# A change to a kernel

A Trainium2 kernel in Tile. Each change is traced through the code before it is run; then its result is given, and at the end why.

## The inputs

From the reference program:

~~~python
D_MODEL = 2048
BATCH = 1
SEQ = 256
DEPTH = 1
DEC_BATCH = 8
DEC_SEQ = 8
PAST_LEN = 1024
PAGE_SIZE = 128
RW_HEADS = 12
RW_HEAD_DIM = 64
RW_WIDTH = RW_HEADS * RW_HEAD_DIM
RW_DECAY_RANK = 64
RW_A_RANK = 64
RW_GATE_RANK = 128
RW_PROJ = 3 * RW_WIDTH + RW_DECAY_RANK + RW_A_RANK + RW_GATE_RANK
RW_GN_EPS = 6.4e-4
SWA_Q_HEADS = 12
SWA_KV_HEADS = 4
SWA_GROUP = SWA_Q_HEADS // SWA_KV_HEADS
SWA_HEAD_DIM = 64
SWA_Q_WIDTH = SWA_Q_HEADS * SWA_HEAD_DIM
SWA_KV_WIDTH = SWA_KV_HEADS * SWA_HEAD_DIM
WINDOW = 128
MEM_TOKENS = 256
MEM_HEADS = 4
MEM_HEAD_DIM = 128
MEM_WIDTH = MEM_HEADS * MEM_HEAD_DIM
N_BRANCH = 3
P_IN = RW_PROJ + SWA_Q_WIDTH + 2 * SWA_KV_WIDTH + MEM_WIDTH + N_BRANCH * D_MODEL
D_FF = 5632
CONV_W = 3
NORM_EPS = 1e-6
kernel_name = 'hybrid_rwkv7_swa_sink_mem_convglu_step'
~~~

The reference program's inputs, by name, type and shape:

~~~text
x_prompt: float32 [1, 256, 2048]
x_sample: float32 [8, 8, 2048]
cache_swa_k: float32 [8, 128, 4, 64]
cache_swa_v: float32 [8, 128, 4, 64]
cache_mem_k: float32 [8, 256, 4, 128]
cache_mem_v: float32 [8, 256, 4, 128]
state_rwkv_shift: float32 [8, 2560]
state_rwkv_wkv: float32 [8, 12, 64, 64]
state_ffn_conv: float32 [8, 2, 5632]
mem_prompt: float32 [1, 256, 2048]
g_pre_mix: float32 [2048]
w_in: float32 [2048, 10496]
mu_rwkv: float32 [2560]
w_decay_up: float32 [64, 768]
w0_decay: float32 [768]
w_a_up: float32 [64, 768]
a0: float32 [768]
w_gate_up: float32 [128, 768]
k_k: float32 [768]
k_a: float32 [768]
r_k: float32 [12, 64]
ln_x_w: float32 [768]
ln_x_b: float32 [768]
swa_sinks: float32 [12]
g_mem: float32 [2048]
w_mem_kv: float32 [2048, 1024]
w_br_rwkv: float32 [768, 2048]
w_br_swa: float32 [768, 2048]
w_br_mem: float32 [512, 2048]
w_o: float32 [2048, 2048]
g_post_mix: float32 [2048]
g_pre_ffn: float32 [2048]
w_ffn_up: float32 [2048, 11264]
conv_w: float32 [3, 5632]
conv_b: float32 [5632]
w_ffn_down: float32 [5632, 2048]
g_post_ffn: float32 [2048]
~~~

## The kernel

This version passes the check below. Parts that the changes do not touch are left out, as marked.

~~~python
from collections import deque
from contextlib import ExitStack
import math
import concourse.bass as bass
import concourse.tile as tile
from concourse import mybir
from concourse._compat import with_exitstack
F32 = mybir.dt.float32
F32R = mybir.dt.float32r
AF = mybir.ActivationFunctionType
ALU = mybir.AluOpType
AX = mybir.AxisListType
PSUM = bass.MemoryType.PSUM
T = 320
TP = 256
TS = 64
C2 = 0.5 * math.exp(-0.5)
NEG = -1.0e30
WPRI = 2000
FILL = (3, 2, 3, 2, 2, 2)
MANUAL = {mybir.EngineType.PE}
MAN2 = {mybir.EngineType.PE, mybir.EngineType.Activation, mybir.EngineType.DVE, mybir.EngineType.Pool}
LA_DMA, LA_SPLIT = 4, 2
HOP = 1.2
HV = (0, 1) * 8
TAIL = ((0, 1, 0), (11, 1, 1), (1, 2, 0), (3, 2, 0), (12, 1, 1), (5, 2, 0), (13, 1, 1), (7, 2, 0), (14, 1, 1), (9, 2, 0), (15, 1, 1))
E0 = 9.0
KKN, TRN_V, PRE = 3.2, 3.6, 4.8
NRM = (4, 3, 2)
UPQ = 7
RST = 2.5
SLV = 2.4
NI_LAT = 6.0
BLK_LAT = 6.0
IT_LAT = 8.0
SOFT = 3.5
SSOFT = 6.0
TRN = 2.0
O_MQ, O_LORA, O_RW, O_G0, O_K, O_V, O_Q, O_G1, O_G2 = 0, 4, 6, 24, 40, 42, 44, 50, 66
CONST_COLS = dict(ident=128, bones=128, ones=1, rmask=320, tmask=64, tmask_s=64, smask=4)
PARAM_COLS = dict(g_pre=16, g_mem=16, g_post_mix=16, g_pre_ffn=16, g_post_ffn=16, mu=20, w0=6, a0=6,
                  kk=6, ka=6, rk=6, lnw=6, lnb=6, cw0=44, cw1=44, cw2=44, cb=44)
def _offsets(cols):
    out, o = {}, 0
    for n, c in cols.items():
        out[n] = slice(o, o + c)
        o += c
    return out, o
COFF, NCONST = _offsets(CONST_COLS)
POFF, NPARAM = _offsets(PARAM_COLS)
@with_exitstack
def tile_hybrid_step(ctx: ExitStack, tc: tile.TileContext, i, o):
    nc = tc.nc
    V, A, G, PE = nc.vector, nc.scalar, nc.gpsimd, nc.tensor
    const = ctx.enter_context(tc.tile_pool(name="const", bufs=1, side="left"))
    wraw = ctx.enter_context(tc.tile_pool(name="wraw", bufs=3, side="left"))
    whl = ctx.enter_context(tc.tile_pool(name="whl", bufs=3, side="left"))
    bigs = ctx.enter_context(ExitStack())
    big = bigs.enter_context(tc.tile_pool(name="big", bufs=2, space=PSUM))
    cst = const.tile([128, NCONST], F32, name="cst")
    prm = const.tile([128, NPARAM], F32, name="prm")
    C = {n: cst[:, s] for n, s in COFF.items()}
    P = {n: prm[:, s] for n, s in POFF.items()}
    def col(name, j=0):
        s = POFF[name]
        return prm[:, s.start + j:s.start + j + 1]
    wpri = [1]
    def wchunk(src, n, raw=None, pin=False, hl=None):
        with tc.high_priority(offset=wpri[0]):
            if raw is None:
                raw = wraw.tile([128, 1024], F32, tag="raw", name="raw")[:, :n]
# ... lines 72 to 74 left out
            if hl is None:
                h = whl.tile([128, 1024], F32R, tag="wh", name="wh")[:, :n]
                l = whl.tile([128, 1024], F32R, tag="wl", name="wl")[:, :n]
# ... lines 78 to 82 left out
    def mm3(ps, h, l, xh, xl, start, stop):
        PE.matmul(ps, h, xh, start=start, stop=False)
        PE.matmul(ps, h, xl, start=False, stop=False)
        PE.matmul(ps, l, xh, start=False, stop=stop)
    def linear(src, nk, xs, n=T):
        nonlocal big
        ps = big.tile([128, 512], F32, tag="big", name="bigps")[:, :n]
        k = 0
        while k < nk:
            m = min(8, nk - k)
            h, l = wchunk(src[:, k * 128:(k + m) * 128], m * 128)
            for j in range(m):
                xh, xl = xs(k + j)
                mm3(ps, h[:, j * 128:(j + 1) * 128], l[:, j * 128:(j + 1) * 128], xh, xl, k + j == 0, k + j == nk - 1)
            k += m
        return ps
    mhalf = const.tile([128, 8], F32, name="mhalf")
    G.memset(mhalf, -0.5)
    TB = ((0, 0, 128), (128, 0, 128), (192, 64, 128))
    def rstd(psum, pool, sq, nh, scale=None, add=None, tbs=TB, pin=False, ex=None):
        n = nh * len(tbs)
        pst = psum.tile([128, 512], F32, tag="sm", name="sm")
        rhs = C["ones"][:, 0:1] if nh == 1 else C["bones"][:, 0:128:64]
        sqs = sq if isinstance(sq, (list, tuple)) else [sq]
        for j, (t0, _, _) in enumerate(tbs):
# ... lines 108 to 111 left out
        v = pool.tile([128, 8], F32, tag="rsv", name="rsv")[:, :n]
        V.tensor_scalar(out=v, in0=pst[:, 0:n], scalar1=scale, scalar2=add, op0=ALU.mult, op1=ALU.add)
        r = pool.tile([128, 8], F32, tag="rsr", name="rsr")[:, :n]
# ... lines 115 to 119 left out
    def spread(psum, ex, nh, tbs=TB):
        ps = psum.tile([128, 512], F32, tag="sm", name="sm")
        n = 0
        for j, (_, c0, c1) in enumerate(tbs):
            lhs = ex[:, j:j + 1].to_broadcast([128, 128]) if nh == 1 else ex[:, j, :]
            PE.matmul(ps[:, n:n + c1 - c0], lhs, C["ident"][:, c0:c1], start=True, stop=True)
            n += c1 - c0
        return ps[:, :n]
    def split(h, l, src):
        A.copy(out=h, in_=src)
        V.tensor_sub(out=l, in0=src, in1=h.bitcast(F32))
    nc.sync.dma_start(out=prm, in_=i["param"])
    xst = ctx.enter_context(ExitStack())
    xp = xst.enter_context(tc.tile_pool(name="xp", bufs=1, side="left"))
    XH = xp.tile([128, 16, T], F32R, name="XH")
    XL = xp.tile([128, 16, T], F32R, name="XL")
    ph1 = ctx.enter_context(ExitStack())
    ap = ph1.enter_context(tc.tile_pool(name="ap", bufs=1, side="left"))
    mkT = ap.tile([128, 4, 256], F32, tag="mkT", name="mkT")
    mv = ap.tile([128, 2, 512], F32, tag="mv", name="mv")
    QKV = ap.tile([128, 10, T], F32, tag="QKV", name="QKV")
    MQ = ap.tile([128, 4, T], F32, tag="MQ", name="MQ")
    xs = lambda k: (XH[:, k, :], XL[:, k, :])
    with tc.tile_pool(name="st", bufs=1, side="right") as st, tc.tile_pool(name="st2", bufs=3, side="right") as st2, \
            tc.tile_pool(name="psk", bufs=4, space=PSUM) as pskp, tc.tile_pool(name="smp0", bufs=2, space=PSUM) as smp, \
            tc.manual_schedule(engines=MAN2):
        MH = st.tile([128, 16, 256], F32R, name="MH")
        ML = st.tile([128, 16, 256], F32R, name="ML")
        xf = st.tile([128, 16, T], F32, name="xf")
        macc = st.tile([128, 2, 256], F32, name="macc")
        xacc = st.tile([128, 2, T], F32, name="xacc")
        psk = [pskp.tile([128, 512], F32, tag="psk", name="psk")[:, :256] for _ in range(4)]
        psv = [big.tile([128, 512], F32, tag="big", name="bigps") for _ in range(2)]
        QF = QKV.rearrange("p m t -> p (m t)")
        spare = [QF[:, q * 1024:q * 1024 + 1024] for q in range(3)]
        def load(dst, src):
            tc.keep_in_program_order(nc.sync.dma_start(out=dst, in_=src))
            return dst
        def raw(q):
            return spare[q // 2] if q < 6 and q % 2 else wraw.tile([128, 1024], F32, tag="raw", name="raw")
        def halves(r, n):
            h = whl.tile([128, 1024], F32R, tag="wh", name="wh")[:, :n]
            l = whl.tile([128, 1024], F32R, tag="wl", name="wl")[:, :n]
            A.copy(out=h, in_=r)
            return h, l
        KR = [(0, 1), (1, 1)] + [(k, 2) for k in range(2, 16, 2)]
        nq = [0]
        def kload(k0, kn):
            m2 = load(st2.tile([128, 2, 256], F32, tag="m2", name="m2", bufs=4)[:, :kn], i["memT"][:, k0:k0 + kn, :])
            r = raw(nq[0])[:, :512 * kn]
            nq[0] += 1
            load(r.rearrange("p (m c) -> p m c", m=4), i["wmk"][:, :, 128 * k0:128 * (k0 + kn)].rearrange("m p c -> p m c"))
            return m2, r
        def kprep(k0, kn, m2, r):
# ... lines 174 to 180 left out
            sq = st2.tile([128, 2, 256], F32, tag="msq", name="msq", bufs=2)[:, :kn]
# ... lines 182 to 197 left out
        def xload(g):
            load(xf[:, 4 * g:4 * g + 4, :], i["xT"][:, 4 * g:4 * g + 4, :])
        def xsquare(g):
            sq = st2.tile([128, 4, T], F32, tag="xsq", name="xsq", bufs=2)
            A.activation(out=sq, in_=xf[:, 4 * g:4 * g + 4, :], func=AF.Square)
            if g == 0:
                G.tensor_add(out=xacc, in0=sq[:, 0:2], in1=sq[:, 2:4])
            else:
                V.tensor_add(out=xacc, in0=xacc, in1=sq[:, 0:2])
                V.tensor_add(out=xacc, in0=xacc, in1=sq[:, 2:4])
        def vmm(c, half=(0, 1)):
            h, l = vw[c]
            for j in half:
                k = 2 * c + j
                hh, ll = h[:, j * 512:(j + 1) * 512], l[:, j * 512:(j + 1) * 512]
                for tb in range(2):
                    xh, xl = MH[:, k, tb * 128:(tb + 1) * 128], ML[:, k, tb * 128:(tb + 1) * 128]
                    PE.matmul(psv[tb], xh, hh, start=k == 0, stop=False)
                    PE.matmul(psv[tb], xh, ll, start=False, stop=False)
                    PE.matmul(psv[tb], xl, hh, start=False, stop=k == 15)
        def normed(k):
            t = st2.tile([128, T], F32, tag="xn", name="xn")
            V.scalar_tensor_tensor(out=t, in0=xf[:, k, :], scalar=col("g_pre", k), in1=SX, op0=ALU.mult, op1=ALU.mult)
            A.copy(out=XH[:, k, :], in_=t)
            G.tensor_sub(out=XL[:, k, :], in0=t, in1=XH[:, k, :].bitcast(F32))
# ... lines 223 to 230 left out
        def vload(c):
            vr.append(load(spare[c // 2] if c % 2 and c < 6 else wraw.tile([128, 1024], F32, tag="raw", name="raw"), i["wmv"][c]))
        def vprep(c):
            h, l = halves(vr[c], 1024)
            V.tensor_sub(out=l, in0=vr[c], in1=h.bitcast(F32))
            vw.append((h, l))
# ... lines 237 to 249 left out
        SM = st.tile([128, 256], F32, name="SM")
        SX = st.tile([128, T], F32, name="SX")
        sm = spread(smp, smt, 1, tbs=TB[:2])
# ... lines 253 to 285 left out
    orpool = orp.enter_context(tc.tile_pool(name="orp", bufs=1, side="right"))
    ORH = orpool.tile([128, 6, T], F32R, name="ORH")
    ORL = orpool.tile([128, 6, T], F32R, name="ORL")
    def chunks(ap):
        return ap.rearrange("p (c t) -> p c t", t=32)
    jobs, threads = deque(), []
    clock = [0.0]
    def push(src, nk, xsel, done, ready=None):
        ch = [[src[:, k * 128:min(k + 8, nk) * 128], min(8, nk - k), None, None] for k in range(0, nk, 8)]
        jobs.append(dict(nk=nk, xs=xsel, done=done, ready=ready, ch=ch, k=0, ps=None))
    def prefetch():
# ... lines 297 to 302 left out
        with tc.high_priority(offset=wpri[0]):
            for c in upcoming[:LA_DMA + 1]:
                if c[2] is None:
                    c[2] = wraw.tile([128, 1024], F32, tag="raw", name="raw")[:, :c[1] * 128]
                    nc.sync.dma_start(out=c[2], in_=c[0])
            for c in upcoming[:LA_SPLIT + 1]:
                if c[3] is None:
                    h = whl.tile([128, 1024], F32R, tag="wh", name="wh")[:, :c[1] * 128]
                    l = whl.tile([128, 1024], F32R, tag="wl", name="wl")[:, :c[1] * 128]
# ... lines 312 to 314 left out
    def step():
# ... lines 316 to 321 left out
        if j["ps"] is None:
            j["ps"] = big.tile([128, 512], F32, tag="big", name="bigps")[:, :T]
# ... lines 324 to 332 left out
    def spawn(gen):
        threads.append([gen, clock[0], None])
# ... lines 335 to 356 left out
    with tc.tile_pool(name="rws", bufs=1, side="right") as rws, tc.tile_pool(name="rwp", bufs=2, side="right") as rwp, \
            tc.tile_pool(name="rwm", bufs=2, side="right") as rwm, tc.tile_pool(name="rw1", bufs=1, side="right") as rw1, \
            tc.tile_pool(name="dsc", bufs=2, space=bass.MemoryType.DRAM) as dsc, \
            tc.tile_pool(name="pea", bufs=2, space=PSUM) as pea, tc.tile_pool(name="pch", bufs=2, space=PSUM) as pch, \
            tc.tile_pool(name="pso", bufs=1, space=PSUM) as psop, tc.tile_pool(name="psb", bufs=1, space=PSUM) as psbp, \
            tc.manual_schedule(engines=MANUAL):
        rwt = est.enter_context(tc.tile_pool(name="rwt", bufs=6, side="left"))
        lw = rws.tile([128, 2, 768], F32, name="lw")
        nc.gpsimd.dma_start(out=lw, in_=i["lora"])
        shs = rws.tile([128, 20, 8], F32, name="shs")
        nc.gpsimd.dma_start(out=shs, in_=i["shift"])
        shout = rws.tile([128, 20, 9], F32, name="shout")
        hw = rws.tile([128, 38], F32, name="hw")
# ... lines 370 to 373 left out
        hka = rws.tile([128, 6], F32, name="hka")
        V.tensor_scalar(out=hka, in0=P["ka"], scalar1=0.5, scalar2=None, op0=ALU.mult)
        rcst = rws.tile([128, 448], F32, name="rcst")
        nc.gpsimd.dma_start(out=rcst, in_=i["rinit"])
        E = rcst[:, 0:192].rearrange("p (i t) -> p i t", t=32)
        DI = rcst[:, 192:448].rearrange("p (b i t) -> p b i t", i=8, t=8)
        lora = [rws.tile([128, T], F32, name=f"lora{j}") for j in range(2)]
        its = [rws.tile([128, 5, 64], F32, name=f"IT{j}") for j in range(2)]
        for j in range(2):
            G.memset(its[j], 0.0)
        AB = rws.tile([128, 7, 128], F32, name="AB")
        G.memset(AB, 0.0)
        PTz = rws.tile([128, 2, 64], F32, name="PTz")
        G.memset(PTz, 0.0)
        def tt():
            return rwt.tile([128, T], F32, tag="t", name="rt")
        def tp():
            return rwp.tile([128, T], F32, tag="p", name="rp")
        def shifted(ps, tix, out):
            pad = rwt.tile([128, 332], F32, tag="pad", name="pad", bufs=1)
# ... lines 394 to 404 left out
        def lora_done(j):
            def done(ps):
                shifted(ps, 18 + j, lora[j])
                state[f"lora{j}"] = True
                if j == 0:
                    A.activation(out=lora[0][0:64, :], in_=lora[0][0:64, :], func=AF.Tanh)
                else:
                    A.activation(out=lora[1], in_=lora[1], func=AF.Tanh, scale=0.5)
                    V.tensor_scalar(out=lora[1], in0=lora[1], scalar1=0.5, scalar2=0.5, op0=ALU.mult, op1=ALU.add)
            return done
        rkv = {}
        def rw_done(hp, n, tix):
            def done(ps):
                rkv[hp, n] = rwt.tile([128, T], F32, tag="rkv", name="rkv", bufs=6)
                shifted(ps, tix, rkv[hp, n])
            return done
        def fill_done(dst, j):
            def done(ps):
                A.copy(out=dst[:, j, :], in_=ps)
            return done
        def gate0_done(m):
            def done(ps):
                A.activation(out=state["merged"][m], in_=ps, func=AF.Tanh, scale=0.5)
            return done
        def early(hp):
# ... lines 430 to 432 left out
            psz, psa = (pea.tile([128, 512], F32, tag="sm", name="sm")[:, :T] for _ in range(2))
# ... lines 434 to 439 left out
            L = tt()
# ... lines 441 to 455 left out
            pc = rwm.tile([128, 16], F32, tag="pc", name="pc")
            G.tensor_copy(out=pc[:, 0:8], in_=eL[:, 31:TP:32])
            G.tensor_copy(out=pc[:, 8:16], in_=eL[:, TP + 7:T:8])
            psn = pea.tile([128, 512], F32, tag="sm", name="sm")[:, :T]
# ... lines 460 to 469 left out
            ar = rwm.tile([128, 2, T], F32, tag="ar", name="ar")
            bk = rwt.tile([128, 10, 64], F32, tag="bk", name="bk", bufs=1)
# ... lines 472 to 477 left out
            BT = rwm.tile([128, 10, 128], F32, tag="BT", name="BT")
            AU = rwm.tile([128, 10, 128], F32, tag="AU", name="AU")
            AP = rwm.tile([128, 5, 128], F32, tag="AP", name="AP")
            fss = [slice(64 * h, 64 * h + 64) for h in range(2)]
            def scores(pv, lo, hi):
                for c in range(lo, hi):
                    for fs in fss:
                        PE.matmul(pv[fs, c - lo, :].rearrange("p (x t) -> p x t", x=2), bk[fs, c, :], ar[fs, :, 32 * c:32 * c + 32], start=True, stop=True)
            def masked(pv, lo, hi, mask):
                V.tensor_mul(out=BT[:, lo:hi, 64:128], in0=pv, in1=C[mask].unsqueeze(1).to_broadcast([128, hi - lo, 64]))
            ps1 = pea.tile([128, 512], F32, tag="sm", name="sm").rearrange("p (c t) -> p c t", t=64)
            ps2 = pea.tile([128, 512], F32, tag="sm", name="sm").rearrange("p (c t) -> p c t", t=64)
# ... lines 490 to 493 left out
            sc = dsc.tile([20, 32, 32], F32, tag="sc", name="sc")
            for h in range(2):
                nc.gpsimd.dma_start(out=sc[10 * h:10 * h + 10].rearrange("u j t -> j u t"), in_=BT[64 * h:64 * h + 32, :, 96:128])
            NI = rw1.tile([128, 32, 32], F32, tag="NI", name="NI")
# ... lines 498 to 502 left out
            ps1 = pea.tile([128, 512], F32, tag="sm", name="sm")
            ps2 = pea.tile([128, 512], F32, tag="sm", name="sm")
# ... lines 505 to 507 left out
            def turned(ps, src):
                for g in range(3):
                    w = 128 if g < 2 else 64
                    PE.transpose(ps[0:w, 128 * g:128 * g + 128], src[:, 128 * g:128 * g + w], C["ident"])
# ... lines 512 to 525 left out
            ps1 = pea.tile([128, 512], F32, tag="sm", name="sm")
# ... lines 527 to 533 left out
            ps1 = pea.tile([128, 512], F32, tag="sm", name="sm").rearrange("p (c t) -> p c t", t=64)
# ... lines 535 to 539 left out
            psb = pea.tile([128, 512], F32, tag="sm", name="sm")[:, :T]
            PE.matmul(psb, C["bones"], sr, start=True, stop=True)
            yield lambda: state["or"] >= hp - 1
            bonus = rwm.tile([128, T], F32, tag="bonus", name="bonus")
# ... lines 544 to 546 left out
        def inverse(hp, NI, it):
            yield lambda: state["inv"] == hp
            yield NI_LAT
            R = rw1.tile([128, 6, 32], F32, tag="R", name="R")
            W = rw1.tile([128, 6, 8], F32, tag="W", name="W")
            prod = rw1.tile([128, 576], F32, tag="prod", name="prod")
            NF = NI[0:120].rearrange("p j t -> p (j t)")
# ... lines 554 to 576 left out
            sc2 = dsc.tile([20, 36, 32], F32, tag="sc2", name="sc2")
            nc.gpsimd.dma_start(out=sc2.rearrange("u i t -> (u i) t").rearrange("(p i) t -> p i t", i=6), in_=R[0:120])
            yield lambda: state["late"] >= hp - 1
            IT = its[hp % 2]
# ... lines 581 to 587 left out
        def late(hp, ar, pc, bonus, BT, it, AU, AP):
            yield lambda: state["late"] == hp
            cs = slice(hp * 128, hp * 128 + 128)
            S0 = rw1.tile([128, 8, 64], F32, tag="S0", name="S0")
            nc.gpsimd.dma_start(out=S0, in_=i["wkv"][hp])
            yield lambda: it[0] is not None
            IT = it[0]
            fss = [slice(64 * h, 64 * h + 64) for h in range(2)]
            uss = [slice(64 * h, 64 * h + 32) for h in range(2)]
            def bank():
                return pch.tile([128, 512], F32, tag="sm", name="sm")
            def solve(ps, lo, hi):
                for p in range(lo, hi):
                    for fs in fss:
                        PE.matmul(ps[fs, 128 * (p - lo):128 * (p - lo) + 128], IT[fs, p, :], AP[fs, p, :], start=True, stop=True)
            def solved(ps, lo, hi):
                for q in range(2):
                    for h in range(2):
                        (A.copy if h else V.tensor_copy)(out=AU[uss[h], 2 * lo + q:2 * hi:2, :],
                                                         in_=ps[64 * h + 32 * q:64 * h + 32 * q + 32, 0:128 * (hi - lo)].rearrange("p (c f) -> p c f", f=128))
# ... lines 608 to 621 left out
            UVm = rw1.tile([128, 512], F32, tag="UVm", name="UVm").rearrange("p (c s v) -> p c s v", s=4, v=64)
# ... lines 623 to 640 left out
            psb = psbp.tile([128, 512], F32, tag="psb", name="psb")
            pso = psop.tile([128, 512], F32, tag="acc", name="pso")
# ... lines 643 to 646 left out
            SA = rw1.tile([128, 8, 64], F32, tag="SA", name="SA")
# ... lines 648 to 680 left out
            psm = pea.tile([128, 512], F32, tag="sm", name="sm")[:, :T]
# ... lines 682 to 686 left out
            ex = rstd(pea, rw1, sq, 2, scale=1.0 / 64, add=6.4e-4,
                      ex=rw1.tile([128, 512], F32, tag="UVm", name="rex")[:, 0:384].rearrange("p (b f) -> p b f", f=128))
# ... lines 689 to 693 left out
            psg = pea.tile([128, 512], F32, tag="sm", name="sm")[:, :T]
# ... lines 695 to 699 left out
        def allearly():
            for hp in range(6):
                yield from early(hp)
# ... lines 703 to 716 left out
        gp = ph1.enter_context(tc.tile_pool(name="gp", bufs=1, side="left", reuse_waits="tile"))
        state["merged"] = merged = [gp.tile([128, T], F32, name=f"merged{m}") for m in range(16)]
        br_ready = lambda: state["or"] == 6
        rwdone = [0]
        def br_done(m):
            def done(ps):
                V.scalar_tensor_tensor(out=merged[m], in0=merged[m], scalar=1.0, in1=ps, op0=ALU.add, op1=ALU.mult)
                rwdone[0] += 1
            return done
# ... lines 726 to 730 left out
    def halved(m):
        if m == 0:
            mq = ap.tile([128, 4 * T], F32R, tag="MQ", name="mgq")
            mk = ap.tile([128, 1024], F32R, tag="mkT", name="mgk")
            mgt.extend([(mq[:, 0:320], mq[:, 320:640]), (mq[:, 640:960], mq[:, 960:1280]), (mk[:, 0:320], mk[:, 320:640])])
        h, l = mgt[m]
        A.activation(out=h, in_=merged[m], func=AF.Copy, scale=0.5)
        V.scalar_tensor_tensor(out=l, in0=merged[m], scalar=0.5, in1=h.bitcast(F32), op0=ALU.mult, op1=ALU.subtract)
    with tc.tile_pool(name="at", bufs=1, side="right") as at, tc.tile_pool(name="at2", bufs=2, side="right") as at2, \
            tc.tile_pool(name="smp1", bufs=3, space=PSUM) as smp, tc.tile_pool(name="accp", bufs=2, space=PSUM) as accp, \
            tc.manual_schedule(engines=MANUAL):
        OSH = at.tile([128, 6, T], F32R, name="OSH")
        OSL = at.tile([128, 6, T], F32R, name="OSL")
        OMH = at.tile([128, 4, T], F32R, name="OMH")
        OML = at.tile([128, 4, T], F32R, name="OML")
        amask = at.tile([128, 768], F32, name="amask")
        nc.gpsimd.dma_start(out=amask, in_=i["amask"])
        snk = at.tile([128, 16], F32, name="snk")
        nc.gpsimd.dma_start(out=snk, in_=i["sinks"])
        def gate_done(m, hold):
            def done(ps):
                hold[m] = at2.tile([128, T], F32, tag="gt", name="gt")
                A.activation(out=hold[m], in_=ps, func=AF.Tanh, scale=0.5)
            return done
        def gbr_done(m, hold, last):
            def done(ps):
                V.scalar_tensor_tensor(out=hold[m], in0=hold[m], scalar=1.0, in1=ps, op0=ALU.add, op1=ALU.mult)
                V.tensor_add(out=merged[m], in0=merged[m], in1=hold[m])
                if last and m < 3:
                    halved(m)
                state["left"] -= 1
            return done
# ... lines 763 to 770 left out
        MS = 128.0 ** -0.5
        def softmax(src, n, scale, th, keep=None):
            mx = at2.tile([128, 1], F32, tag="mx" + th, name="mx")
            V.tensor_reduce(out=mx, in_=src, axis=AX.X, op=ALU.max)
            V.tensor_scalar(out=mx, in0=mx, scalar1=-scale, scalar2=None, op0=ALU.mult)
            pr = at2.tile([128, 384], F32, tag="pr" + th, name="pr")[:, :n]
            sm = at2.tile([128, 1], F32, tag="sum" + th, name="sum")
# ... lines 778 to 784 left out
        def transposed(pr, widths, th):
            pst = smp.tile([128, 512], F32, tag="sm", name="sm")
            for j, (lo, w) in enumerate(widths):
                PE.transpose(pst[0:w, 128 * j:128 * j + 128], pr[:, lo:lo + w], C["ident"])
            pt = at2.tile([128, 384], F32, tag="pt" + th, name="pt")
            if all(w == 128 for _, w in widths):
                V.tensor_copy(out=pt[:, :128 * len(widths)], in_=pst[:, :128 * len(widths)])
            else:
                for j, (lo, w) in enumerate(widths):
                    V.tensor_copy(out=pt[0:w, 128 * j:128 * j + 128], in_=pst[0:w, 128 * j:128 * j + 128])
            return pt
        def mem_unit(h, qb, pso):
            pss = smp.tile([128, 512], F32, tag="sm", name="sm")
            PE.matmul(pss[:, 0:256], MQ[:, h, 128 * qb:128 * qb + 128], mkT[:, h, :], start=True, stop=True)
            pr = softmax(pss[:, 0:256], 256, MS, "p")
            yield SOFT
            pt = transposed(pr, ((0, 128), (128, 128)), "p")
            yield TRN
            for kb in range(2):
                PE.matmul(pso[:, 128 * qb:128 * qb + 128], mv[:, kb, 128 * h:128 * h + 128],
                          pt[:, 128 * kb:128 * kb + 128], start=kb == 0, stop=kb == 1)
        def mem_prompt(h):
            pso = accp.tile([128, 512], F32, tag="acc", name="pso")
            for qb in range(2):
                yield from mem_unit(h, qb, pso)
            split(OMH[:, h, 0:TP], OML[:, h, 0:TP], pso[:, 0:TP])
            state["om"] += 1
        def mem_sample():
            for b in range(8):
                bg, s = b // 4, b % 4
                if s == 0:
                    po = accp.tile([128, 512], F32, tag="accs", name="psos", bufs=1)
                ck = at2.tile([128, 4, 256], F32, tag="ck", name="ck")
                nc.gpsimd.dma_start(out=ck, in_=i["cmk"][b])
                cv = at2.tile([128, 2, 512], F32, tag="cv", name="cv")
                nc.gpsimd.dma_start(out=cv, in_=i["cmv"][b])
                yield 4.0
                pss = smp.tile([128, 512], F32, tag="sm", name="sm")
                qc = TP + 32 * bg
                for h in range(4):
                    PE.matmul(pss[32 * h:32 * h + 32, 0:256], MQ[:, h, qc:qc + 32], ck[:, h, :], start=True, stop=True,
                              tile_position=(0, 32 * h))
                pr = softmax(pss[:, 0:256], 256, MS, "s", C["smask"][:, s:s + 1])
                yield SOFT
                pt = transposed(pr, ((0, 128), (128, 128)), "s")
                yield TRN
                for kb in range(2):
                    for h in range(4):
                        PE.matmul(po[32 * h:32 * h + 32, 0:128], pt[:, 128 * kb + 32 * h:128 * kb + 32 * h + 32],
                                  cv[:, kb, 128 * h:128 * h + 128], start=s + kb == 0, stop=s + kb == 4, tile_position=(0, 32 * h))
                if s == 3:
                    ob = at2.tile([128, 128], F32, tag="ob", name="ob")
                    A.copy(out=ob, in_=po[:, 0:128])
                    yield TRN
                    pst = smp.tile([128, 512], F32, tag="sm", name="sm")
                    PE.transpose(pst[:, 0:128], ob, C["ident"])
                    split(OMH[:, :, qc:qc + 32], OML[:, :, qc:qc + 32], pst[:, 0:128].rearrange("p (h t) -> p h t", t=32))
            state["om"] += 1
        Vt = at.tile([128, 2, 256], F32, name="Vt")
        Vn = at.tile([64, 256], F32, name="Vn")
        QS = at.tile([128, 2, 8, 32], F32, name="QS")
        def values():
            for j in range(2):
                pst = smp.tile([128, 512], F32, tag="sm", name="sm")
# ... lines 849 to 863 left out
        def sink_softmax(src, mask, n, sinkcol, blocks, th):
            pr = sm_ = at2.tile([128, 384], F32, tag="pr" + th, name="pr")[:, :n]
            V.tensor_add(out=sm_, in0=src, in1=mask)
            nb = len(blocks)
            st_ = at2.tile([128, 8], F32, tag="stat" + th, name="stat")
            for j, (lo, hi) in enumerate(blocks):
                V.tensor_reduce(out=st_[:, j:j + 1], in_=sm_[:, lo:hi], axis=AX.X, op=ALU.max)
            V.tensor_scalar(out=st_[:, 0:nb], in0=st_[:, 0:nb], scalar1=0.125, scalar2=sinkcol, op0=ALU.mult, op1=ALU.max)
            V.tensor_scalar(out=st_[:, 2:2 + nb], in0=st_[:, 0:nb], scalar1=-1.0, scalar2=None, op0=ALU.mult)
            A.activation(out=st_[:, 4:4 + nb], in_=st_[:, 0:nb], func=AF.Exp, scale=-1.0, bias=sinkcol)
            for j, (lo, hi) in enumerate(blocks):
                A.activation(out=pr[:, lo:hi], in_=sm_[:, lo:hi], func=AF.Exp, scale=0.125, bias=st_[:, 2 + j:3 + j],
                             accum_out=st_[:, 6 + j:7 + j])
            V.tensor_add(out=st_[:, 4:4 + nb], in0=st_[:, 4:4 + nb], in1=st_[:, 6:6 + nb])
            V.reciprocal(out=st_[:, 4:4 + nb], in_=st_[:, 4:4 + nb])
            for j, (lo, hi) in enumerate(blocks):
                V.tensor_scalar(out=pr[:, lo:hi], in0=pr[:, lo:hi], scalar1=st_[:, 4 + j:5 + j], scalar2=None, op0=ALU.mult)
            return pr
        def swa_prompt(ti):
            pso = accp.tile([128, 512], F32, tag="acc", name="pso")
            for r in range(2):
                rs = slice(64 * r, 64 * r + 64)
                n = 2 * (ti // 3) + r
                head = 3 * n + ti % 3
                kt = 6 + ti // 3
                pss = smp.tile([128, 512], F32, tag="sm", name="sm")
                PE.matmul(pss[:, 0:128], QKV[rs, ti, 0:128], QKV[rs, kt, 0:128], start=True, stop=True)
                PE.matmul(pss[:, 128:384], QKV[rs, ti, 128:256], QKV[rs, kt, 0:256], start=True, stop=True)
                pr = sink_softmax(pss[:, 0:384], amask[:, 0:384], 384, snk[:, head:head + 1], ((0, 128), (128, 384)), "p")
                yield SSOFT
                pt = transposed(pr, ((0, 128), (128, 128), (256, 128)), "p")
                yield TRN
                vd = slice(64 * n, 64 * n + 64)
                PE.matmul(pso[rs, 0:256], Vt[:, 0, vd], pt[:, 0:256], start=True, stop=False)
                PE.matmul(pso[rs, 128:256], Vt[:, 1, vd], pt[:, 256:384], start=False, stop=True)
            split(OSH[:, ti, 0:TP], OSL[:, ti, 0:TP], pso[:, 0:TP])
            state["os"] += 1
        def swa_sample(n2):
            for bg in range(2):
                po = accp.tile([128, 512], F32, tag="accs", name="psos", bufs=1)
                ck = at2.tile([128, 4, 128], F32, tag="ck", name="sck")
                nc.gpsimd.dma_start(out=ck, in_=i["csk"][4 * bg:4 * bg + 4, :, n2, :].rearrange("b p j -> p b j"))
                cv = at2.tile([128, 4, 128], F32, tag="cv", name="scv")
                nc.gpsimd.dma_start(out=cv, in_=i["csv"][4 * bg:4 * bg + 4, :, 128 * n2:128 * n2 + 128].rearrange("b p d -> p b d"))
                yield 4.0
                for r in range(2):
                    rs = slice(64 * r, 64 * r + 64)
                    n = 2 * n2 + r
                    pss = smp.tile([128, 512], F32, tag="sm", name="sm")
                    for s in range(4):
                        b = 4 * bg + s
                        q = QS[rs, n2, b, :]
                        PE.matmul(pss[32 * s:32 * s + 32, 0:128], q, ck[rs, s, :], start=True, stop=True,
                                  tile_position=(64 * r, 32 * s))
                        PE.matmul(pss[32 * s:32 * s + 32, 128:192], q, QKV[rs, 6 + n2, TP:T], start=True, stop=True,
                                  tile_position=(64 * r, 32 * s))
                    pr = sink_softmax(pss[:, 0:192], amask[:, 384 + 192 * bg:576 + 192 * bg], 192, snk[:, 12 + n:13 + n], ((0, 192),), "s")
                    yield SSOFT
                    pt = transposed(pr, ((0, 128), (128, 64)), "s")
                    yield TRN
                    vd = slice(64 * r, 64 * r + 64)
                    PE.matmul(po[:, vd], pt[0:64, 128:256], Vn[:, 64 * n:64 * n + 64], start=True, stop=False)
                    for s in range(4):
                        PE.matmul(po[32 * s:32 * s + 32, vd], pt[:, 32 * s:32 * s + 32], cv[:, s, vd], start=False, stop=True,
                                  tile_position=(0, 32 * s))
                ob = at2.tile([128, 128], F32, tag="ob", name="ob")
                A.copy(out=ob, in_=po[:, 0:128])
                yield TRN
                pst = smp.tile([128, 512], F32, tag="sm", name="sm")
                PE.transpose(pst[:, 0:128], ob, C["ident"])
                src = pst[:, 0:128].rearrange("p (s g t) -> p g s t", g=4, t=8)[:, 0:3]
                h, l = (z[:, 3 * n2:3 * n2 + 3, TP + 32 * bg:TP + 32 * bg + 32].rearrange("p g (s t) -> p g s t", t=8) for z in (OSH, OSL))
                split(h, l, src)
            state["os"] += 1
        def seq(*gens):
            for g in gens:
                yield from g
# ... lines 941 to 945 left out
    big = bigc.enter_context(tc.tile_pool(name="bigb", bufs=6, space=PSUM, side="right"))
    orp.close()
    hp_ = ctx.enter_context(tc.tile_pool(name="hp", bufs=1, side="right"))
    hres = hp_.tile([128, 16, T], F32, name="hres")
    S2 = hp_.tile([128, T], F32, name="S2")
    wx = ctx.enter_context(ExitStack())
    W4 = wx.enter_context(tc.tile_pool(name="w4", bufs=1, side="left")).tile([128, 2, 1024], F32R, name="W4")
    with tc.tile_pool(name="mg", bufs=1, side="right") as mg, tc.tile_pool(name="mg2", bufs=2, side="right") as mg2, \
            tc.tile_pool(name="smp2", bufs=2, space=PSUM) as smp:
        MG = [mg.tile([128, 1024 + 13 * T], F32R, name=f"MG{q}") for q in range(2)]
# ... lines 956 to 958 left out
        oacc = mg.tile([128, T], F32, name="oacc")
        for m in range(16):
            nc.gpsimd.dma_start(out=merged[m], in_=i["xT"][:, m, :])
        qf = ap.tile([128, 10 * T], F32R, tag="QKV", name="wq")
        vf = ap.tile([128, 1024], F32R, tag="mv", name="wv")
# ... lines 964 to 966 left out
        def upchunk(q):
            wc[q] = wchunk(i["wup"][q % 4][:, q // 4 * 1024:q // 4 * 1024 + 1024], 1024, hl=spare.get(q))
        def warm(n):
            ps = big.tile([128, 512], F32, tag="big", name="bigps")[:, :T]
            for _ in range(n):
                PE.matmul(ps, wc[1][0][:, 0:128], mgt[15][0], start=True, stop=True)
        def stats(pst, sqs, q0, nq):
            for q, sq_ in enumerate(sqs, q0):
                for j, (t0, _, _) in enumerate(TB):
                    PE.matmul(pst[:, j:j + 1], sq_[:, t0:t0 + 128], C["ones"][:, 0:1], start=q + j == 0, stop=q == nq - 1,
                              skip_group_check=True)
        def scale_of(pst):
            v = mg2.tile([128, 8], F32, tag="rsv", name="rsv")[:, :3]
            V.tensor_scalar(out=v, in0=pst[:, 0:3], scalar1=1.0 / 2048, scalar2=1e-6, op0=ALU.mult, op1=ALU.add)
            r = mg2.tile([128, 8], F32, tag="rsr", name="rsr")[:, :3]
            G.tensor_tensor(out=r, in0=v, in1=mhalf[:, :3], op=ALU.pow)
            return r
        order = ExitStack()
        for m in range(16):
            ps = linear(i["wo"][m], 16, lambda k: mgt[k])
            if m == 15:
                pss = [big.tile([128, 512], F32, tag="big", name="bigps")[:, :T] for _ in range(4)]
# ... lines 989 to 992 left out
                pst = smp.tile([128, 512], F32, tag="sm", name="sm")
                stats(pst, [oacc], 0, 2)
                warm(3)
            sq = mg2.tile([128, T], F32, tag="sq", name="sq", bufs=3)
# ... lines 997 to 1005 left out
        rs = scale_of(pst)
        warm(7)
        SO = spread(smp, rs, 1)
        warm(9)
        def low(k):
            V.scalar_tensor_tensor(out=XL[:, k, :], in0=hres[:, k, :], scalar=col("g_pre_ffn", k),
                                   in1=XH[:, k, :].bitcast(F32), op0=ALU.mult, op1=ALU.subtract)
# ... lines 1013 to 1034 left out
        pst = smp.tile([128, 512], F32, tag="sm", name="sm")
# ... lines 1036 to 1041 left out
    with tc.tile_pool(name="ff", bufs=1, side="left") as ff, tc.tile_pool(name="fft", bufs=2, side="left") as fft, \
            tc.tile_pool(name="ffa", bufs=16, side="left") as ffa, tc.tile_pool(name="smp3", bufs=2, space=PSUM) as smp:
        yacc = ff.tile([128, 16, T], F32, name="yacc")
        cst_in = ff.tile([128, 44, 8, 2], F32, name="cst_in")
        nc.gpsimd.dma_start(out=cst_in, in_=i["conv"])
        cout = ff.tile([128, 44, 9, 2], F32, name="cout")
        facc = ff.tile([128, T], F32, name="facc")
        j = 0
        for g, gn in enumerate((8, 8, 8, 8, 8, 4)):
            fs = []
            for jj in range(gn):
                psz = first.pop(0) if first else linear(i["wup"][2 * j], 16, xs)
                zp = fft.tile([128, 340], F32, tag="zp", name="zp")
# ... lines 1055 to 1062 left out
                c = fft.tile([128, 336], F32, tag="cv", name="cv")
# ... lines 1064 to 1068 left out
                vs = fft.tile([128, T], F32, tag="vs", name="vs")
# ... lines 1070 to 1073 left out
                fh = ffa.tile([128, T], F32R, tag="fh", name="fh")
                fl = ffa.tile([128, T], F32R, tag="fl", name="fl")
# ... lines 1076 to 1081 left out
            for m in range(16):
# ... lines 1083 to 1088 left out
                if g == 5:
                    sq = fft.tile([128, T], F32, tag="sq", name="sq")
# ... lines 1091 to 1097 left out
        SY = ff.tile([128, T], F32, name="SY")
        pst = smp.tile([128, 512], F32, tag="sm", name="sm")
        wps = smp.tile([128, 512], F32, tag="sm", name="sm")[:, :T]
# ... lines 1101 to 1107 left out
        v = fft.tile([128, 8], F32, tag="rsv", name="rsv")[:, :3]
        V.tensor_scalar(out=v, in0=pst[:, 0:3], scalar1=1.0 / 2048, scalar2=1e-6, op0=ALU.mult, op1=ALU.add)
        r = fft.tile([128, 8], F32, tag="rsr", name="rsr")[:, :3]
        G.tensor_tensor(out=r, in0=v, in1=mhalf[:, :3], op=ALU.pow)
        bigc.close()
        with tc.tile_pool(name="pt", bufs=3, space=PSUM) as ptp:
            sy = spread(smp, r, 1)
            A.copy(out=SY, in_=sy)
            for m, n, en in TAIL:
# ... lines 1117 to 1122 left out
                t = ptp.tile([128, 2, 512], F32, tag="t", name="pt")[:, :n, :T]
# ... lines 1124 to 1147 left out
    for bg in range(2):
# ... lines 1149 to 1151 left out
    amask = np.where(np.concatenate([b0, b1] + ms, 1), 0.0, NEG).astype(f)
# ... lines 1153 to 1161 left out
def kernel(x_prompt, x_sample, cache_swa_k, cache_swa_v, cache_mem_k, cache_mem_v,
# ... lines 1163 to 1170 left out
    A = np.ascontiguousarray
    def mtiles(w):
        K, M = w.shape
        return A(np.asarray(w).reshape(K // 128, 128, M // 128, 128).transpose(2, 1, 0, 3).reshape(M // 128, 128, -1))
    def fcol(v):
        return np.asarray(v).reshape(-1, 128).T
# ... lines 1177 to 1181 left out
    tiles = np.asarray(w_in).reshape(2048, 82, 128)
    qcols = []
    for ti in range(6):
# ... lines 1185 to 1202 left out
    const, amask, rinit = _constants(np)
# ... lines 1204 to 1211 left out
    sinks = A(np.concatenate([np.broadcast_to(sk, (128, 12)), np.tile(srow, (4, 1))], 1))
# ... lines 1213 to 1229 left out
    ins = {n: nc.dram_tensor("in_" + n, a.shape, F32, kind="ExternalInput").ap() for n, a in arrays.items()}
    oaps = {n: nc.dram_tensor("out_" + n, s, F32, kind="ExternalOutput").ap() for n, s in outs.items()}
# ... lines 1232 to 1249 left out
~~~

## The check

Each version is built for the chip and then run in the instruction-level simulator with its race detector on. The run must end, and the outputs must be finite and agree with the reference within bounds. A version can fail by a data race, a semaphore race, a deadlock, NaN or inf, wrong values, a read of memory that it has not written, or a refusal by the build. The simulator fills memory that was never written with NaN and refuses most reads of bytes that still belong to an earlier tile. Tile gives a tile its slot at its first write; tiles of one tag take their slots in the order in which the code first writes them, while other ready work may be reordered; a deadlock over slots is found when the kernel is built.

## Change 1, to the kernel above

~~~diff
--- before.py
+++ after.py
@@ -34,7 +34,7 @@
 BLK_LAT = 6.0
 IT_LAT = 8.0
 SOFT = 3.5
-SSOFT = 6.0
+SSOFT2, TRN2 = 9.0, 3.6
 TRN = 2.0
 O_MQ, O_LORA, O_RW, O_G0, O_K, O_V, O_Q, O_G1, O_G2 = 0, 4, 6, 24, 40, 42, 44, 50, 66
 CONST_COLS = dict(ident=128, bones=128, ones=1, rmask=320, tmask=64, tmask_s=64, smask=4)
@@ -737,7 +737,7 @@
         A.activation(out=h, in_=merged[m], func=AF.Copy, scale=0.5)
         V.scalar_tensor_tensor(out=l, in0=merged[m], scalar=0.5, in1=h.bitcast(F32), op0=ALU.mult, op1=ALU.subtract)
     with tc.tile_pool(name="at", bufs=1, side="right") as at, tc.tile_pool(name="at2", bufs=2, side="right") as at2, \
-            tc.tile_pool(name="smp1", bufs=3, space=PSUM) as smp, tc.tile_pool(name="accp", bufs=2, space=PSUM) as accp, \
+            tc.tile_pool(name="smp1", bufs=4, space=PSUM) as smp, tc.tile_pool(name="accp", bufs=1, space=PSUM) as accp, \
             tc.manual_schedule(engines=MANUAL):
         OSH = at.tile([128, 6, T], F32R, name="OSH")
         OSL = at.tile([128, 6, T], F32R, name="OSL")
@@ -800,20 +800,22 @@
             yield SOFT
             pt = transposed(pr, ((0, 128), (128, 128)), "p")
             yield TRN
+            if qb == 0:
+                pso.append(accp.tile([128, 512], F32, tag="acc", name="pso"))
             for kb in range(2):
-                PE.matmul(pso[:, 128 * qb:128 * qb + 128], mv[:, kb, 128 * h:128 * h + 128],
+                PE.matmul(pso[0][:, 128 * qb:128 * qb + 128], mv[:, kb, 128 * h:128 * h + 128],
                           pt[:, 128 * kb:128 * kb + 128], start=kb == 0, stop=kb == 1)
         def mem_prompt(h):
-            pso = accp.tile([128, 512], F32, tag="acc", name="pso")
+            pso = []
             for qb in range(2):
                 yield from mem_unit(h, qb, pso)
-            split(OMH[:, h, 0:TP], OML[:, h, 0:TP], pso[:, 0:TP])
+            split(OMH[:, h, 0:TP], OML[:, h, 0:TP], pso[0][:, 0:TP])
             state["om"] += 1
         def mem_sample():
             for b in range(8):
                 bg, s = b // 4, b % 4
                 if s == 0:
-                    po = accp.tile([128, 512], F32, tag="accs", name="psos", bufs=1)
+                    po = accp.tile([128, 512], F32, tag="accs", name="psos")
                 ck = at2.tile([128, 4, 256], F32, tag="ck", name="ck")
                 nc.gpsimd.dma_start(out=ck, in_=i["cmk"][b])
                 cv = at2.tile([128, 2, 512], F32, tag="cv", name="cv")
@@ -879,53 +881,58 @@
             for j, (lo, hi) in enumerate(blocks):
                 V.tensor_scalar(out=pr[:, lo:hi], in0=pr[:, lo:hi], scalar1=st_[:, 4 + j:5 + j], scalar2=None, op0=ALU.mult)
             return pr
+        halves2 = [slice(64 * r, 64 * r + 64) for r in range(2)]
         def swa_prompt(ti):
+            kt = 6 + ti // 3
+            pss = [smp.tile([128, 512], F32, tag="sm", name="sm") for _ in range(2)]
+            for lo, hi, q0, k1 in ((0, 128, 0, 128), (128, 384, 128, 256)):
+                for c in range(2):
+                    for r, rs in enumerate(halves2):
+                        qs = slice(64 * (c ^ r), 64 * (c ^ r) + 64)
+                        PE.matmul(pss[r][qs, lo:hi], QKV[rs, ti, q0 + qs.start:q0 + qs.stop], QKV[rs, kt, 0:k1], start=True, stop=True)
+            prs = []
+            for r in range(2):
+                head = 6 * (ti // 3) + 3 * r + ti % 3
+                prs.append(sink_softmax(pss[r][:, 0:384], amask[:, 0:384], 384, snk[:, head:head + 1], ((0, 128), (128, 384)), "p"))
+            yield SSOFT2
+            pts = [transposed(pr, ((0, 128), (128, 128), (256, 128)), "p") for pr in prs]
+            yield TRN2
             pso = accp.tile([128, 512], F32, tag="acc", name="pso")
-            for r in range(2):
-                rs = slice(64 * r, 64 * r + 64)
-                n = 2 * (ti // 3) + r
-                head = 3 * n + ti % 3
-                kt = 6 + ti // 3
-                pss = smp.tile([128, 512], F32, tag="sm", name="sm")
-                PE.matmul(pss[:, 0:128], QKV[rs, ti, 0:128], QKV[rs, kt, 0:128], start=True, stop=True)
-                PE.matmul(pss[:, 128:384], QKV[rs, ti, 128:256], QKV[rs, kt, 0:256], start=True, stop=True)
-                pr = sink_softmax(pss[:, 0:384], amask[:, 0:384], 384, snk[:, head:head + 1], ((0, 128), (128, 384)), "p")
-                yield SSOFT
-                pt = transposed(pr, ((0, 128), (128, 128), (256, 128)), "p")
-                yield TRN
-                vd = slice(64 * n, 64 * n + 64)
-                PE.matmul(pso[rs, 0:256], Vt[:, 0, vd], pt[:, 0:256], start=True, stop=False)
-                PE.matmul(pso[rs, 128:256], Vt[:, 1, vd], pt[:, 256:384], start=False, stop=True)
+            vd = [slice(64 * (2 * (ti // 3) + r), 64 * (2 * (ti // 3) + r) + 64) for r in range(2)]
+            for r, rs in enumerate(halves2):
+                PE.matmul(pso[rs, 0:256], Vt[:, 0, vd[r]], pts[r][:, 0:256], start=True, stop=False)
+            for r, rs in enumerate(halves2):
+                PE.matmul(pso[rs, 128:256], Vt[:, 1, vd[r]], pts[r][:, 256:384], start=False, stop=True)
             split(OSH[:, ti, 0:TP], OSL[:, ti, 0:TP], pso[:, 0:TP])
             state["os"] += 1
         def swa_sample(n2):
             for bg in range(2):
-                po = accp.tile([128, 512], F32, tag="accs", name="psos", bufs=1)
+                po = accp.tile([128, 512], F32, tag="accs", name="psos")
                 ck = at2.tile([128, 4, 128], F32, tag="ck", name="sck")
                 nc.gpsimd.dma_start(out=ck, in_=i["csk"][4 * bg:4 * bg + 4, :, n2, :].rearrange("b p j -> p b j"))
                 cv = at2.tile([128, 4, 128], F32, tag="cv", name="scv")
                 nc.gpsimd.dma_start(out=cv, in_=i["csv"][4 * bg:4 * bg + 4, :, 128 * n2:128 * n2 + 128].rearrange("b p d -> p b d"))
                 yield 4.0
-                for r in range(2):
-                    rs = slice(64 * r, 64 * r + 64)
-                    n = 2 * n2 + r
-                    pss = smp.tile([128, 512], F32, tag="sm", name="sm")
+                pss = [smp.tile([128, 512], F32, tag="sm", name="sm") for _ in range(2)]
+                for s in range(4):
+                    for r, rs in enumerate(halves2):
+                        q = QS[rs, n2, 4 * bg + s, :]
+                        PE.matmul(pss[r][32 * s:32 * s + 32, 0:128], q, ck[rs, s, :], start=True, stop=True,
+                                  tile_position=(64 * r, 32 * s))
+                        PE.matmul(pss[r][32 * s:32 * s + 32, 128:192], q, QKV[rs, 6 + n2, TP:T], start=True, stop=True,
+                                  tile_position=(64 * r, 32 * s))
+                prs = [sink_softmax(pss[r][:, 0:192], amask[:, 384 + 192 * bg:576 + 192 * bg], 192,
+                                    snk[:, 12 + 2 * n2 + r:13 + 2 * n2 + r], ((0, 192),), "s") for r in range(2)]
+                yield SSOFT2
+                pts = [transposed(pr, ((0, 128), (128, 64)), "s") for pr in prs]
+                yield TRN2
+                for r, rs in enumerate(halves2):
+                    PE.matmul(po[:, rs], pts[r][0:64, 128:256], Vn[:, 128 * n2 + 64 * r:128 * n2 + 64 * r + 64], start=r == 0, stop=False,
+                              skip_group_check=True)
+                for r, rs in enumerate(halves2):
                     for s in range(4):
-                        b = 4 * bg + s
-                        q = QS[rs, n2, b, :]
-                        PE.matmul(pss[32 * s:32 * s + 32, 0:128], q, ck[rs, s, :], start=True, stop=True,
-                                  tile_position=(64 * r, 32 * s))
-                        PE.matmul(pss[32 * s:32 * s + 32, 128:192], q, QKV[rs, 6 + n2, TP:T], start=True, stop=True,
-                                  tile_position=(64 * r, 32 * s))
-                    pr = sink_softmax(pss[:, 0:192], amask[:, 384 + 192 * bg:576 + 192 * bg], 192, snk[:, 12 + n:13 + n], ((0, 192),), "s")
-                    yield SSOFT
-                    pt = transposed(pr, ((0, 128), (128, 64)), "s")
-                    yield TRN
-                    vd = slice(64 * r, 64 * r + 64)
-                    PE.matmul(po[:, vd], pt[0:64, 128:256], Vn[:, 64 * n:64 * n + 64], start=True, stop=False)
-                    for s in range(4):
-                        PE.matmul(po[32 * s:32 * s + 32, vd], pt[:, 32 * s:32 * s + 32], cv[:, s, vd], start=False, stop=True,
-                                  tile_position=(0, 32 * s))
+                        PE.matmul(po[32 * s:32 * s + 32, rs], pts[r][:, 32 * s:32 * s + 32], cv[:, s, rs], start=False, stop=True,
+                                  tile_position=(0, 32 * s), skip_group_check=True)
                 ob = at2.tile([128, 128], F32, tag="ob", name="ob")
                 A.copy(out=ob, in_=po[:, 0:128])
                 yield TRN
~~~

### Trace

1. The diff by hunk.
   - Constants: `SSOFT` goes; `SSOFT2, TRN2` arrive.
   - Pools: `smp1` goes from 3 to 4 buffers and `accp` from 2 to 1.
   - `mem_unit`/`mem_prompt`: `pso` becomes a list, filled at `qb == 0`.
   - `mem_sample` and `swa_sample`: `accs` loses its explicit `bufs=1`.
   - `swa_prompt`: two `pss` banks, 64-column score matmuls, two `pr`, two `pt`, then `pso` (tag `acc`).
   - `swa_sample`: the same pairing, and one `start` for both column halves of `po`.

2. Names. Is `SSOFT` still read? Its two printed uses, in `swa_prompt` and `swa_sample`, both become `SSOFT2`, and `TRN` stays defined. `halves2` is set before both generators and differs from the function `halves`. The left-out lines cannot be searched.

3. PSUM space. Before, `smp1` took 3 banks, `acc` 2 and `accs` 1, which is 6. After, it is 4, 1 and 1 (`accs` takes the pool default of 1), again 6. With the two banks of `big` the total is 8, the bank count per partition that the Trainium skill gives on its PSUM page.

4. `swa_prompt` scores, by hand. For `(0, 128, 0, 128)`:
   - c=0, r=0: `qs` is 0:64, operands on partitions 0:64, output `pss[0][0:64, 0:128]`.
   - c=0, r=1: `qs` is 64:128, operands on partitions 64:128, output `pss[1][64:128, 0:128]`.
   - c=1, r=0: output `pss[0][64:128]`, queries 64:128.
   - c=1, r=1: output `pss[1][0:64]`, queries 0:64.

   For `(128, 384, 128, 256)` the last trip has c=1, r=1, queries 128:192, keys 0:256, output `pss[1][0:64, 128:384]`. All 128 rows and 384 columns of both banks are covered, and each row gets its own query. The old pair of matmuls gave the same product.

5. Do two row tiles ever write one bank at the same time? The skill's PSUM page says that two TensorE writes from different row tiles of one tiling mode into one bank and quadrant raise a collision. Here partitions 0:64 feed only `pss[0]` and 64:128 only `pss[1]`, and two live tiles hold different banks. Concurrent matmuls therefore land in separate banks. A slot's next owner first waits for the readers of the old one.

6. Are the off-diagonal positions legal? With c=1 the operands start at row 0 and the output at partition 64, or the reverse. The skill's TensorE page takes the row position from the operands' start and the column position from the output's start, at multiples of 32. (0,64) and (64,0) suit a 64 by 64 tile. No position is written out here; the printed `PE.matmul(pso[rs, 0:256], ...)` already leaves a column start of 64 to be inferred. Each score region is written once with `start=True`, so bits cleared by a neighbour's start have no partial sum to lose.

7. Softmax indices. `head = 6 * (ti // 3) + 3 * r + ti % 3` against the old `3 * (2 * (ti // 3) + r) + ti % 3`: for ti=5, r=1 both give 11. In the sample part `12 + 2 * n2 + r` equals `12 + n`; with n2=1, r=1 it is 15, the last of the 16 columns of `snk`.

8. Two `pr` live across `yield SSOFT2`: does `bufs=2` hold them? Tag `prp` gets `prs[0]` and `prs[1]`. Both are read by the transposes of the same unit, which precede the next unit's score matmuls on PE, kept in written order. The next `tensor_add` into `pr` thus waits only on PE work already behind it. `ptp` likewise holds two tiles, read by matmuls that come before the next transposes. `stat` is read only inside `sink_softmax`, up to its last `tensor_scalar`.

9. The four `sm` slots. Suppose the prompt thread fills two and the sample thread two. The fifth `sm` tile, a transpose target, needs one of these four `pss` released. Its only reader is `V.tensor_add(out=sm_, in0=src, in1=mask)`, which needs a `pr` slot; that is freed by earlier transposes (step 8). DVE is not in `MANUAL`, so no written DVE order ties it to later PE work. No cycle forms.

10. `acc` with one slot. In `swa_prompt` the tile is first written after `TRN2`, and `split` reads it with no yield between. In `mem_prompt` it is held from qb=0 through the yields of qb=1. If another generator wrote `acc` in that gap, PE would block on a slot that only a later PE matmul and split could free. Which generators run side by side stands in left-out lines 941 to 945. The printed code shows `seq` and one suffix `"p"` for all prompt scratch, `"s"` for sample scratch, which fits one serial thread each; inside one thread no second `acc` appears in the gap. `accs` had one slot before too, so its lifetime is not tightened.

11. Does the moved `pso` allocation break the list? `mem_prompt` makes a fresh `[]`; qb=0 appends one tile; qb=1 reuses `pso[0]`, columns 128:256. Each qb starts its own group: qb=1's start clears bits, but columns 0:128 are finished and keep their data.

12. `po` in `swa_sample`. r=0: `pts[0][0:64, 128:256]` gives 128 output partitions, columns 0:64, `start=True`. That clears the whole bank's bits in four quadrants and sets columns 0:64. r=1: columns 64:128, `start=False`; those bits are clear, so it overwrites, whatever the slot held. The eight later matmuls, for example r=1, s=3 on `po[96:128, 64:128]`, add where bits are set. Had r=1 kept `start=True` here, r=0's pending sum would have been overwritten; `start=r == 0` closes that. `skip_group_check=True` is on all ten, and `stats` in the printed kernel uses it with one start over separate columns.

13. Row tiles into `po`: both `Vn` matmuls use partitions 0:64, one row tile; the cache matmuls use all 128 rows, the same position (0, 32s) as before. The full-row matmuls share rows with the first ones, so they are not disjoint row tiles running side by side. `Vn` columns `128 * n2 + 64 * r` equal the old `64 * n`.

14. Sample scores: for s=3, r=1, `pss[1][96:128, 0:128]` comes from partitions 64:128 at (64, 96). Row tile 0 writes only `pss[0]`. The scores cover all 128 rows and 192 columns before the softmax reads. `pt` row range 64:128 of columns 128:256 is never written, and the only read there is `[0:64, 128:256]`.

15. Weighing. No certain fault was met. The riskiest new access is the r=1 write to `po` without a start, closed by r=0's `start=r == 0` over the same bank and all quadrants. The remaining doubt is the single `acc` slot if prompt generators run side by side, a deadlock that the printed lines do not show. A pass is forecast.

Verdict before the run: it passes the check (chance of passing: 85 in 100).

### Result

The version passed the check. It also gave the right result on a Trainium2 chip.

## Why change 1 passed

A near version failed with a data race:

~~~text
PsumBankConflict: PSUM bank conflict (core 0): PE WRITE(sm_7249) and the earlier PE WRITE(sm_7249) both use PSUM bank 3, partitions 0-31, and nothing orders them: the earlier instruction is PE instruction #4238 and engine PE is only synchronized with PE instructions through #4203. PSUM collision: two Tensor Engine matmuls from different row tiles (stationary operands at SBUF partitions 0 and 64, tiling mode 64x32) write the same PSUM bank quadrant (partitions 0-31 and 0-31) without ordering. The PE array runs different row tiles of one tiling mode concurrently; on trn2 this is NRT error 1004 (PSUM_COLLISION) at 4 or more fp32 columns per matmul and silently wrong sums at 1-2 columns.
[cut]
~~~

From that version to this one (the hunks that bear on the fault; 6 others are left out):

~~~diff
--- before.py
+++ after.py
@@ -912,13 +914,13 @@
                 nc.gpsimd.dma_start(out=cv, in_=i["csv"][4 * bg:4 * bg + 4, :, 128 * n2:128 * n2 + 128].rearrange("b p d -> p b d"))
                 yield 4.0
-                pss = smp.tile([128, 512], F32, tag="sm", name="sm")
+                pss = [smp.tile([128, 512], F32, tag="sm", name="sm") for _ in range(2)]
                 for s in range(4):
                     for r, rs in enumerate(halves2):
                         q = QS[rs, n2, 4 * bg + s, :]
-                        PE.matmul(pss[32 * s:32 * s + 32, 256 * r:256 * r + 128], q, ck[rs, s, :], start=True, stop=True,
+                        PE.matmul(pss[r][32 * s:32 * s + 32, 0:128], q, ck[rs, s, :], start=True, stop=True,
                                   tile_position=(64 * r, 32 * s))
-                        PE.matmul(pss[32 * s:32 * s + 32, 256 * r + 128:256 * r + 192], q, QKV[rs, 6 + n2, TP:T], start=True, stop=True,
+                        PE.matmul(pss[r][32 * s:32 * s + 32, 128:192], q, QKV[rs, 6 + n2, TP:T], start=True, stop=True,
                                   tile_position=(64 * r, 32 * s))
-                prs = [sink_softmax(pss[:, 256 * r:256 * r + 192], amask[:, 384 + 192 * bg:576 + 192 * bg], 192,
+                prs = [sink_softmax(pss[r][:, 0:192], amask[:, 384 + 192 * bg:576 + 192 * bg], 192,
                                     snk[:, 12 + 2 * n2 + r:13 + 2 * n2 + r], ((0, 192),), "s") for r in range(2)]
                 yield SSOFT2
@@ -926,9 +928,10 @@
                 yield TRN2
                 for r, rs in enumerate(halves2):
-                    PE.matmul(po[:, rs], pts[r][0:64, 128:256], Vn[:, 128 * n2 + 64 * r:128 * n2 + 64 * r + 64], start=True, stop=False)
+                    PE.matmul(po[:, rs], pts[r][0:64, 128:256], Vn[:, 128 * n2 + 64 * r:128 * n2 + 64 * r + 64], start=r == 0, stop=False,
+                              skip_group_check=True)
                 for r, rs in enumerate(halves2):
                     for s in range(4):
                         PE.matmul(po[32 * s:32 * s + 32, rs], pts[r][:, 32 * s:32 * s + 32], cv[:, s, rs], start=False, stop=True,
-                                  tile_position=(0, 32 * s))
+                                  tile_position=(0, 32 * s), skip_group_check=True)
                 ob = at2.tile([128, 128], F32, tag="ob", name="ob")
                 A.copy(out=ob, in_=po[:, 0:128])
~~~

The easiest place to break is `swa_sample`'s scores. The loop alternates `for r, rs in enumerate(halves2)` inside `for s in range(4)`, so matmuls with operands at partitions 0 and 64 follow each other with nothing between them. The line that keeps this right is `pss = [smp.tile([128, 512], F32, tag="sm", name="sm") for _ in range(2)]`, with writes to `pss[r]`: each row tile has its own bank.

The near version had one `pss` and put r at columns `256 * r`. Its message names two PE writes to one `sm` tile, bank 3, partitions 0-31, from row tiles 0 and 64 in tiling mode 64x32. The pair is likely the s=0 scores of r=0 and r=1. The rule is in the message and on the skill's PSUM page: different row tiles must not write one bank and quadrant at the same time, and disjoint columns do not help.

The old kernel ran r=0 and r=1 apart, each with its own `pss`. `swa_prompt` also gives each row half its own `pss[r]`.

The second risk is `po`. `start=r == 0` keeps r=1's first matmul from clearing the bits of r=0's open sum. The near version had `start=True` for both; by the PSUM page that loses r=0's `Vn` term, but its reported failure came as the race, so this effect is not run.

The trace in hindsight. Steps 5 and 14 decided it: partitions 0:64 write only `pss[0]`, 64:128 only `pss[1]`, which is the difference the near message turns on. Step 12 closed the other real risk, and its count of ten matmuls (two plus eight) holds. Recounted: the last prompt trip gives `pss[1][0:64, 128:384]` with queries 128:192; head 11 and sink column 15 agree.

Step 10 rested on left-out lines for which generators run together; the pass settles that one `acc` slot did not deadlock this build. The off-diagonal positions of step 6 were accepted by the build, and the chip run gave the right result. Step 2's doubt about an unseen use of `SSOFT` did not come true in the run.

To carry over. When matmuls from SBUF partitions 0 and 64 are interleaved on PE in one tiling mode and write the same PSUM quadrants with nothing ordering them, check that each row tile writes its own PSUM bank, since disjoint columns of one bank do not separate them. When two accumulation groups then stay open on disjoint columns of the same quadrants of one bank, check that only the first one issued carries `start`; groups in different quadrants, like the two halves of `pso`, each carry their own.
